# A change to a kernel

A Trainium2 kernel in raw Bass. Each change is traced through the code before it is run; then its result is given, and at the end why.

## The inputs

From the reference program:

~~~python
D_MODEL = 1024
BATCH = 1
SEQ = 1024
DEPTH = 1
N_MLA_HEADS = 4
MLA_NOPE_DIM = 64
MLA_ROPE_DIM = 32
MLA_QK_DIM = MLA_NOPE_DIM + MLA_ROPE_DIM
MLA_V_DIM = 64
MLA_Q_RANK = 384
MLA_KV_RANK = 256
MLA_WIDTH = N_MLA_HEADS * MLA_V_DIM
N_FOX_HEADS = 4
FOX_HEAD_DIM = 64
FOX_WIDTH = N_FOX_HEADS * FOX_HEAD_DIM
FOX_FORGET_BIAS_INIT = 3.0
S5_GROUPS = 16
S5_GROUP_CH = 16
S5_STATE = 64
S5_WIDTH = S5_GROUPS * S5_GROUP_CH
N_BRANCHES = 3
BRANCH_WIDTH = 256
D_FF = 2816
CONV_WIDTH = 3
Q_BLOCK = 128
ROPE_THETA = 10000.0
NORM_EPS = 1e-6
NEG_INF = -1e30
IN_WIDTHS = (MLA_Q_RANK, MLA_KV_RANK, MLA_ROPE_DIM,
             FOX_WIDTH, FOX_WIDTH, FOX_WIDTH, N_FOX_HEADS,
             S5_WIDTH, N_BRANCHES * D_MODEL)
D_IN = sum(IN_WIDTHS)
kernel_name = "hybrid_mla_fox_s5_gated_trunk"
~~~

The reference program's inputs, by name, type and shape:

~~~text
x: float32 [1, 1024, 1024]
positions: int32 [1, 1024]
attn_norm_g: float32 [1, 1024]
w_in: float32 [1, 1024, 4772]
q_lat_norm_g: float32 [1, 384]
w_uq: float32 [1, 384, 4, 96]
kv_lat_norm_g: float32 [1, 256]
w_ukv: float32 [1, 256, 4, 128]
mla_q_norm_g: float32 [1, 96]
mla_k_norm_g: float32 [1, 96]
fox_q_norm_g: float32 [1, 64]
fox_k_norm_g: float32 [1, 64]
fox_f_bias: float32 [1, 4]
s5_lambda_re: float32 [1, 16, 64]
s5_lambda_im: float32 [1, 16, 64]
s5_b_re: float32 [1, 16, 64, 16]
s5_b_im: float32 [1, 16, 64, 16]
s5_c_re: float32 [1, 16, 16, 64]
s5_c_im: float32 [1, 16, 16, 64]
s5_d: float32 [1, 16, 16]
s5_log_step: float32 [1, 16]
s5_w_glu: float32 [1, 256, 256]
s5_b_glu: float32 [1, 256]
w_branch: float32 [1, 3, 256, 1024]
w_out: float32 [1, 1024, 1024]
ffn_norm_g: float32 [1, 1024]
w_up: float32 [1, 1024, 5632]
ffn_conv_w: float32 [1, 3, 5632]
w_down: float32 [1, 2816, 1024]
~~~

## The kernel

This version passes the check below. Parts that the changes do not touch are left out, as marked.

~~~python
from contextlib import ExitStack
import math
import numpy as np
import concourse.bass as bass
from concourse import mybir
F32 = mybir.dt.float32
F32R = mybir.dt.float32r
BF16 = mybir.dt.bfloat16
I32 = mybir.dt.int32
ALU = mybir.AluOpType
ACT = mybir.ActivationFunctionType
AX = mybir.AxisListType
P = 128
T, D, KD = 1024, 1024, 8
TT = T // P
BANK = 512
Q_RANK, KV_RANK = 384, 256
H, NOPE, ROPE = 4, 64, 32
QK = NOPE + ROPE
VD = 64
FH, FD = 4, 64
GR, GC, ST = 16, 16, 64
# ... lines 23 to 25 left out
EPS = 1e-6
# ... lines 27 to 31 left out
C_F = C_FQ + 768
C_U = C_F + FH
# ... lines 34 to 53 left out
def cols(tensor, off, *dims):
    n = math.prod(dims)
    ap = tensor[:, off:off + n]
    if len(dims) == 1:
        return ap
    names = "abcd"[:len(dims)]
    return ap.rearrange(f"p ({' '.join(names)}) -> p {' '.join(names)}",
                        **{k: v for k, v in zip(names[1:], dims[1:])})
def setup(nc, ctx, ins):
# ... lines 63 to 76 left out
    m.R = m.sb("split_arena", [P, RW], F32R)
    r_at = nc.sbuf_base - 4 * RW
    m.F = m.sb("plain_arena", [P, FW], F32)
    f_at = nc.sbuf_base - 4 * FW
    def plain_in_r(name, off, n):
        return nc.alloc_sbuf_tensor_at(name, [P, n], F32, offset=r_at + 4 * off)[:]
    def split_in_f(name, off, n):
        return nc.alloc_sbuf_tensor_at(name, [P, n], F32R, offset=f_at + 4 * off)[:]
    m.plain_in_r, m.split_in_f = plain_in_r, split_in_f
# ... lines 86 to 89 left out
    m.vecs = m.sb("vecs", [P, 3 * P])
# ... lines 91 to 101 left out
    m.dve_step, m.pool_step = (Chain(ctx.enter_context(nc.semaphore(n))) for n in ("dve_step", "pool_step"))
# ... lines 103 to 105 left out
    m.scr_act = nc.dram_tensor("scr_act", (FF // P, P, T), F32, kind="Internal").ap()
    m.scr_lat = nc.dram_tensor("scr_lat", (P, TT * 672), F32, kind="Internal").ap()
# ... lines 108 to 110 left out
class NormAndTurn:
# ... lines 112 to 114 left out
        self.sq_done, self.ms_done, self.rstd_done, self.scaled, self.turned, self.hi_done, self.done = (
            m.sem(f"{tag}_{n}") for n in ("sq", "ms", "rstd", "scaled", "turned", "hi", "lo"))
        self.ssq, self.rstd, self.expo = m.stat[:, 0:TT], m.stat[:, 8:8 + TT], m.stat[:, 16:16 + TT]
# ... lines 118 to 146 left out
    def turn(self, pe, fills):
        for n in fills:
            half, k = divmod(n, KD)
            if k == 0:
                pe.wait_ge(self.scaled, 4 * half + 4)
# ... lines 152 to 163 left out
    def lo(self, dve, fills):
        for n in fills:
            half, k = divmod(n, KD)
            cut = slice(half * BANK, (half + 1) * BANK)
# ... lines 168 to 170 left out
def stage_load_norm_project(m):
    nc = m.nc
# ... lines 173 to 199 stand in the diff
    w_hi_done, w_lo_done, prod, out_act, out_dve = (m.sem(n) for n in ("pw_hi", "pw_lo", "p_prod", "p_act", "p_dve"))
    m.lat_out, m.u_out = m.sem("lat_out"), m.sem("u_out")
    lat_ssq, lat_expo, lat_rstd = m.stat[:, 24:40], m.stat[:, 40:56], m.statb[:, 0:2 * TT]
    lat_parts = ((0, Q_RANK), (Q_RANK, Q_RANK + KV_RANK))
    lat_sq, lat_ms, lat_rstd_done, lat_normed = (m.sem(f"p_lat_{n}") for n in ("sq", "ms", "rstd", "normed"))
# ... lines 205 to 209 left out
    pair_mm, pair_copied, pair_added, b_sums, sums_made, sum_hi, sum_lo = (
        m.sem(f"pair_{n}") for n in ("mm", "copied", "added", "b_sums", "sums_made", "sum_hi", "sum_lo"))
    def part(a, tokens, inner):
# ... lines 213 to 224 left out
        return 8 * (1, 7, 6, 5).index(j) + 2 * t + 2
    def adds(block, t=3):
# ... lines 227 to 238 stand in the diff
        return sum(len(pieces(i // TT, i % TT)) for i in range(n % 2, n + 1, 2))
    LAST = (nch - 1) * TT
# ... lines 241 to 246 stand in the diff
    z, e, den, s1, s2, acc, tot, pre, cum, ez, half_power = (cols(m.F, 17008 + 32 * i, TT, FH) for i in range(11))
    ones, upper = m.cidx[:, 0:P], m.vecs[:, 0:P]
    fb, flat = m.rowg[:, 320:324], lambda a: a.rearrange("p t h -> p (t h)")
    sq_done, ms_done, rstd_done, fox_const, z_done, e_done, log_done, sum_done = (
        m.sem(f"fox_{n}") for n in ("sq", "ms", "rstd", "const", "z", "e", "log", "sum"))
    scaled = m.fox_scaled = m.sem("fox_scaled")
    m.fox_bias = m.sem("fox_bias")
    m.fox_gain = [m.colv[:, 155 + i:156 + i] for i in range(2)]
    m.prod_all = lambda eng: eng.wait_ge(prod, tiles)
    m.gate_fill = GateFill(m, GATE_PLAN)
# ... lines 257 to 264 stand in the diff
        for i in range(4):
            sp.dma_start(nrm.rows[:, i, :], m.ins["x"][0, i * P:(i + 1) * P, :]).then_inc(x_in[i], 16)
        n = chunks[0][1]
        for (a, b), done in zip(FIRST, first_in):
            sp.dma_start(raw[0][:, a:b, 0:n], w_src[:, a:b, 0:n]).then_inc(done, 16)
# ... lines 270 to 272 left out
        at = 0
# ... lines 274 to 277 left out
        for i, v in enumerate((m.ins["fox_q_norm_g"], m.ins["fox_k_norm_g"])):
            sp.dma_start(m.colv[0:FD, 155 + i:156 + i], v[0].rearrange("(d o) -> d o", o=1)).then_inc(row_in, 16)
# ... lines 280 to 288 left out
        sp.wait_ge(w_lo_done, b_split(2))
# ... lines 290 to 307 stand in the diff
        m.pool_step(nc.gpsimd.memset(m.ident[:], 0.0))
        m.pool_step(nc.gpsimd.affine_select(out=m.ident[:], in_=m.ident[:], compare_op=ALU.not_equal, fill=1.0,
                                            base=0, pattern=[[-1, P]], channel_multiplier=1))
        m.pool_step(nc.gpsimd.tensor_copy(m.identb[:], m.ident[:]))
        m.pool_step(nc.gpsimd.memset(m.maskb[:], 0.0))
        nc.gpsimd.affine_select(out=m.maskb[:], in_=m.maskb[:], compare_op=ALU.is_ge, fill=NEG,
                                base=0, pattern=[[-1, P]], channel_multiplier=1).then_inc(const, 1)
        pool.wait_ge(const, 1)
        nrm.powers(pool)
        m.pool_step(nc.gpsimd.memset(lat_expo, -0.5))
        pool.wait_ge(vec_turned, 1)
        for i in range(2):
            ssq_part, expo_part, rstd_part = (a.rearrange("p (n t) -> p n t", n=2)[:, :, 4 * i:4 * i + 4] for a in (lat_ssq, lat_expo, lat_rstd))
            pool.wait_ge(lat_ms, i + 1)
            nc.gpsimd.tensor_tensor(rstd_part, ssq_part, expo_part, ALU.pow).then_inc(lat_rstd_done, 1)
        pool.wait_ge(w_lo_done, b_split(6))
        m.pool_step(nc.gpsimd.memset(flat(half_power), -0.5))
# ... lines 325 to 340 stand in the diff
        pe.wait_ge(vec_in, 96)
        for j in range(CONV):
            nc.tensor.transpose(m.ps[:, 5, j * P:j * P + 44], m.vecs[0:44, j * P:(j + 1) * P], m.ident[0:44, 0:44])
        nc.tensor.transpose(m.ps[:, 5, 3 * P:3 * P + 67], m.vecs[0:67, 0:P], m.ident[0:67, 0:67]).then_inc(vec_turned, 1)
        def product(c, t, k, bank):
            width = chunks[c][1]
            hi, lo = (a[:, k, t * P:(t + 1) * P] for a in (m.h_hi, m.h_lo))
            wh, wl = w_hi[c % 2][:, k, 0:width], w_lo[c % 2][:, k, 0:width]
# ... lines 349 to 356 left out
        for half in range(2):
# ... lines 358 to 391 left out
        for t in range(TT):
# ... lines 393 to 397 left out
            for k in range(KD):
                if t == 0 and k % HALF == 0:
                    pe.wait_ge(w_lo_done, b_split(6) + 1 + k // HALF)
# ... lines 401 to 406 left out
        pe.wait_ge(out_act, copied(LAST + 4))
        pe.wait_ge(out_dve, copied(LAST + 5))
    def scalar(act):
# ... lines 410 to 412 left out
        at = 44
        for v in (m.ins["attn_norm_g"], m.ins["ffn_norm_g"], m.ins["q_lat_norm_g"], m.ins["kv_lat_norm_g"], m.ins["s5_b_glu"]):
            n = v.shape[1] // P
            act.dma_start(m.vecs[at:at + n, 0:P], v[0].rearrange("(r c) -> r c", c=P)).then_inc(vec_in, 16)
            at += n
        def split(c, half):
            if c == 0:
                act.wait_ge(raw_in[1], 16)
                src = raw[1]
# ... lines 422 to 428 stand in the diff
                act.wait_ge(raw_in[RAW_OF[n]], {0: 16, 1: 32, 6: 16}[n])
# ... lines 430 to 433 left out
            nc.scalar.activation(b_hi[1 - n % 2], quarter[RAW_OF[n]], ACT.Copy).then_inc(w_hi_done, 1)
        def sum_high(z, made, after, parts):
            act.wait_ge(sums_made, made)
            act.wait_ge(*after)
            for to, src in parts:
                nc.scalar.activation(to, src, ACT.Copy).then_inc(sum_hi, 1)
        def copy_block(j, tokens, half):
            for t in range(4):
                act.wait_ge(pair_mm, mm_of(j, t))
                for to, first, width in pair_pieces(half, 4 * tokens + t):
                    nc.scalar.activation(to, m.ps[:, PAIR_BANK[j] + t, first:first + width], ACT.Copy).then_inc(pair_copied, 1)
                yield
        def split_first(i):
            (a, b), n = FIRST[i], chunks[0][1]
            act.wait_ge(first_in[i], 16)
            nc.scalar.activation(w_hi[0][:, a:b, 0:n], raw[0][:, a:b, 0:n], ACT.Copy).then_inc(w_hi_done, 1)
        def lat_squares(t):
            act.wait_ge((out_act, out_dve)[t % 2], copied(t))
            act.wait_ge(pair_added, adds((t // 4, 0), t % 4))
            for i, (a, b) in enumerate(lat_parts):
# ... lines 454 to 466 stand in the diff
        split_first(0)
# ... lines 468 to 485 left out
        def pair():
# ... lines 487 to 508 left out
            for t in range(4):
                next(p5)
                if t < 3:
# ... lines 512 to 518 stand in the diff
            if n % 2 == 0:
# ... lines 520 to 544 stand in the diff
            step(V.tensor_tensor(s1, e, den, ALU.mult))
            step(V.tensor_tensor(s2, s1, s1, ALU.mult))
            step(V.tensor_scalar(acc, s2, 2.0 / 17, 2.0 / 15, ALU.mult, ALU.add))
            for k in (13, 11, 9, 7, 5, 3, 1):
                step(V.tensor_tensor(acc, acc, s2, ALU.mult))
                step(V.tensor_scalar(acc, acc, 2.0 / k, None, ALU.add))
            step(V.tensor_tensor(acc, acc, s1, ALU.mult))
            V.scalar_tensor_tensor(out=z, in0=z, scalar=0.0, in1=acc, op0=ALU.min, op1=ALU.subtract).then_inc(log_done, 1)
        def forget_sums():
# ... lines 554 to 559 left out
            q_hi, q_lo = (a[:, :, 0:FH, FD + 2 * FH + i] for i, a in ((0, aug_r), (1, m.aug)))
            k_hi, k_lo = (a[:, :, FH, FD + i:FD + 2 * FH:2] for i, a in ((0, aug_r), (1, m.aug)))
            step(V.tensor_copy(q_hi, cum))
# ... lines 563 to 582 stand in the diff
            dve.wait_ge(w_hi_done, b_split(n))
            V.tensor_tensor(b_lo[1 - n % 2], quarter[RAW_OF[n]], f32(b_hi[1 - n % 2]), ALU.subtract).then_inc(w_lo_done, 1)
        def b_sum(n, to, x, y, op):
            if n:
                dve.wait_ge(b_sums, n)
            V.tensor_tensor(quarter[to], quarter[x], quarter[y], op).then_inc(b_sums, 1)
        a11, a12, a21, a22 = ([f32(part(a, t, i)) for a in (m.h_hi, m.h_lo)] for t in range(2) for i in range(2))
        def first_sum():
            dve.wait_ge(nrm.done, 2 * KD)
            for cut, to in ((slice(0, 2), spare), (slice(2, 4), s_sum[1][:, 2:4])):
                step(V.tensor_tensor(to, a11[0][:, cut], a21[0][:, cut], ALU.subtract))
                step(V.tensor_tensor(to, to, a11[1][:, cut], ALU.add))
                ins = V.tensor_tensor(to, to, a21[1][:, cut], ALU.subtract)
# ... lines 596 to 636 left out
        def pair():
# ... lines 638 to 667 left out
            split(1, 0), split(1, 1)
            add_block(5, 1, 1, 3, 5)
# ... lines 670 to 677 stand in the diff
            nc.vector.tensor_tensor(w_lo[0][:, a:b, 0:n], raw[0][:, a:b, 0:n], f32(w_hi[0][:, a:b, 0:n]), ALU.subtract).then_inc(w_lo_done, 1)
        def norms(first, last):
            nrm.mean(dve, first)
            for i in range(first, last):
# ... lines 682 to 687 stand in the diff
        nc.vector.tensor_copy(m.colv[:, 132:155], m.ps[:, 5, 3 * P + 44:3 * P + 67]).then_inc(vec_done, 1)
# ... lines 689 to 711 left out
        for n in range(tiles):
            if n == 4:
                nrm.lo(dve, range(KD + 4, 2 * KD))
                first_sum()
                dve.wait_ge(raw_in[1], 48)
# ... lines 717 to 750 stand in the diff
class GateFill:
    PER_HALF = 3 * KD
    def __init__(self, m, plan):
# ... lines 754 to 756 left out
        at = 2 * KD * T
        self.raw, self.stage = cols(m.F, 17920, KD, P), cols(m.F, 17408, BANK)
        at += 12 * T
        self.w_hi = [cols(m.R, at + 2 * i * T, KD, P) for i in range(2)]
        self.w_lo = [cols(m.R, at + (2 * i + 1) * T, KD, P) for i in range(2)]
        self.w_in, self.hi, self.lo, self.half_mm, self.out, self.stored = (
            m.lasting_sem(f"gate_{n}") for n in ("w_in", "hi", "lo", "mm", "out", "stored"))
        self.at = {"pe": 0, "act": 0}
        self.copied = self.split = self.loaded = self.saved = 0
        self.w_src = m.ins["w_in"][0].rearrange("(k p) n -> p k n", p=P)
    def load(self, sp):
        u, self.loaded = self.loaded, self.loaded + 1
        if u < self.count:
            d, n = divmod(u, 3)
            if u:
                sp.wait_ge(self.lo, u)
            sp.dma_start(self.raw, self.w_src[:, :, C_G + n * D + d * P:C_G + n * D + (d + 1) * P]).then_inc(self.w_in, 16)
# ... lines 774 to 785 left out
    def tensor(self, pe, n):
        m, nc = self.m, self.m.nc
        for i in range(self.at["pe"], self.at["pe"] + n):
# ... lines 789 to 797 left out
            src = (m.h_hi, m.h_lo, m.h_hi)[which]
# ... lines 799 to 830 left out
    def gpsimd(self, pool, n):
        for u in range(self.split, min(self.split + n, self.count)):
            pool.wait_ge(self.hi, u + 1)
            self.m.nc.gpsimd.tensor_tensor(self.w_lo[u % 2], self.raw, f32(self.w_hi[u % 2]), ALU.subtract).then_inc(self.lo, 1)
        self.split += n
# ... lines 836 to 846 left out
FOX_FILL = [(14, 9), (4, 11), (2, 10), (0, 12), (0, 10), (0, 6), (8, 6), (8, 10)] + LATER_HEAD * (H - 2) + LAST_HEAD
# ... lines 848 to 855 left out
PAIRS = TT // 2
# ... lines 857 to 860 left out
class Attention:
# ... lines 862 to 873 left out
        self.S = [m.ps[:, 2 * i:2 * i + 2, :].rearrange("p b n -> p (b n)") for i in range(2)]
# ... lines 875 to 880 left out
        self.at = {f: n for n, f in enumerate(fills)}
# ... lines 882 to 885 left out
        which = {3: ("q", h + 1, 0), 5: ("q", h + 1, 1), 6: ("k", h + 1, 0), 7: ("k", h + 1, 1)}
# ... lines 887 to 904 left out
    def turn(self, pe, f):
# ... lines 906 to 913 left out
        else:
# ... lines 915 to 919 left out
            src = self.q_of if what == "q" else self.k_of
# ... lines 921 to 930 left out
        S = self.S[s % 2]
# ... lines 932 to 939 left out
    def values(self, pe, n):
# ... lines 941 to 950 left out
        last = 2 * p + 1
        for j in range(last + 1):
            tiles, to = (slice(first, second + 1, second - first), o) if j < last else (slice(second, second + 1), o[:, 1:2, :])
# ... lines 954 to 992 left out
    def place(self, f):
# ... lines 994 to 998 left out
        what, h, half = x
        to = self.q_t if what == "q" else self.k_t
# ... lines 1001 to 1011 left out
        (hi, _), src = self.place(f)
        gain = self.gain["qk".index(x[0])] if self.gain and x[0] in "qk" else 1.0
        self.m.nc.scalar.activation(hi, src, ACT.Copy, scale=gain).then_inc(self.hi, 1)
# ... lines 1015 to 1025 left out
        h, half = divmod(g, 2)
# ... lines 1027 to 1030 left out
        h, half, main, other = self.out_rows(g)
# ... lines 1032 to 1036 left out
        h, half, _, _ = self.out_rows(g)
# ... lines 1038 to 1079 left out
        S, least, mask = self.S[b][:, 0:keys], self.nmax[:, b:b + 1], self.mask_of(s)
# ... lines 1081 to 1087 left out
        V = self.m.nc.vector
# ... lines 1089 to 1093 left out
        (hi, lo), src = self.place(f)
        dve.wait_ge(self.hi, f + 1)
        what = self.fills[f][0]
        if self.gain and what in "qk":
# ... lines 1098 to 1102 left out
        h, half, main, _ = self.out_rows(g)
# ... lines 1104 to 1107 left out
        h, half, _, _ = self.out_rows(g)
# ... lines 1109 to 1112 left out
    def vector(self, dve, between=lambda dve: None, second=lambda what: None):
        for f in self.first_fills():
            self.split_lo(dve, f)
        between(dve)
        self.maximum(dve, 0)
        self.maximum(dve, 1)
        second("q")
        for s in range(ATT_STEPS + 1):
            h, i = divmod(s, TT)
            last = h + 1 >= H
            if s < ATT_STEPS:
                self.norm(dve, s)
            if i == 7 and not last:
                self.maximum(dve, s + 1)
            if s:
                for f in self.fills_of("p", s - 1):
                    self.split_lo(dve, f)
            if self.later:
                self.later(dve, s, True)
            if s + 2 < ATT_STEPS and i != 6:
                self.maximum(dve, s + 2)
            if s == 0:
                second("k")
            if s < ATT_STEPS:
                for f in self.qk_fills(s):
                    self.split_lo(dve, f)
            if s % 4 == 1 and s > 4:
                self.out_sum(dve, s // 4 - 1)
            if s % 4 == 2 and s > 4:
                self.out_lo(dve, s // 4 - 1)
            if self.later:
                self.later(dve, s, False)
        g = ATT_STEPS // 4 - 1
        self.out_sum(dve, g)
        self.out_lo(dve, g)
class PairedScores(Attention):
# ... lines 1149 to 1181 left out
        keys, at = (i + 1) * P, slice(i * P, (i + 1) * P)
        S = self.S[s % 2]
# ... lines 1184 to 1195 left out
        cut, bank = slice(x[2] * BANK, (x[2] + 1) * BANK), self.m.ps[:, 4 + f % 2, :]
# ... lines 1197 to 1209 left out
        (hi, _), src = self.place(f)
        gain = self.gain_of(f, KR if x[0] == "q" else FD)
        self.m.nc.scalar.activation(hi, src, ACT.Copy, scale=gain).then_inc(self.hi, 1)
# ... lines 1213 to 1222 left out
        (hi, lo), src = self.place(f)
# ... lines 1224 to 1226 left out
    def copy_q(self, pool, h, half):
        cut = slice(half * BANK, (half + 1) * BANK)
        pool.wait_ge(self.hi, self.at["q", h, half] + 1)
        self.m.nc.gpsimd.tensor_copy(self.q_both[0:FD, cut], f32(self.q_high[0:FD, cut])).then_inc(self.q_copied, 1)
def stage_fox(m):
    nc = m.nc
    aug = m.aug
    W0 = 2 * KD * T
    q_t = [cols(m.R, W0 + i * T, T) for i in range(2)]
    vv = [cols(m.R, W0 + 4 * T + h * T, TT, 2 * VD) for h in range(H)]
    k_t = [cols(m.R, W0 + 10 * T + i * T, T) for i in range(2)]
# ... lines 1238 to 1240 left out
    m.br_hi = cols(m.R, W0, 6, T)
    m.br_lo = cols(m.R, W0 + 6 * T, 6, T)
# ... lines 1243 to 1250 stand in the diff
        pe.wait_ge(v_lo, h + 1)
    fill = m.gate_fill
    bias_turned, bias_in_place = m.sem("fox_bias_turned"), m.sem("fox_bias_in_place")
    att = PairedScores(m, q_t, k_t, bias_in_place, vv, q_t, k_t, p_buf, pt, osum, 1, ready, fill, FOX_FILL, m.fox_gain, v_ready)
    att.mask_rows = ((2, m.bf16_in_r("fox_mask", W0 + 3 * T + BANK, T)),)
    bias_rows = m.ps[0:KR - FD, 1:3, :].rearrange("p b n -> p (b n)")
    att.first_bias = lambda act: bias_copy(act, 0)
    def sync(sp):
        fill.store(sp, 0)
        fill.load(sp)
        fill.store(sp, 1)
# ... lines 1262 to 1268 stand in the diff
            hi, lo = value_halves(vv, h)
            pool.wait_ge(v_hi, h + 1)
            nc.gpsimd.tensor_tensor(lo, fv[:, :, h, :], f32(hi), ALU.subtract).then_inc(v_lo, 1)
        made = OPENING[1]
        for s in range(ATT_STEPS):
            ahead, behind = FOX_FILL[s]
            made += ahead
            for f in att.qk_fills(s):
                what, h, half = att.fills[f]
                if what == "q":
                    fill.gpsimd(pool, min(FOX_UNITS + 1, fill.begun(made)) - fill.split)
                    att.copy_q(pool, h, half)
            made += behind
        fill.gpsimd(pool, FOX_UNITS + 1 - fill.split)
    def bias_copy(act, half):
        act.wait_ge(bias_turned, 1)
        cut = slice(half * BANK, (half + 1) * BANK)
        nc.scalar.activation(k_t[1][FD:KR, cut], bias_rows[:, cut], ACT.Copy).then_inc(bias_in_place, 1)
# ... lines 1287 to 1293 left out
    def scalar(act):
        att.scalar(act, second_bias, values)
        fill.copy_made(act)
    def tensor(pe):
        pe.wait_ge(m.fox_bias, 2)
        pe.wait_ge(m.fox_aug_ready, 1)
        for t in range(TT):
            tr = nc.tensor.transpose(m.ps[0:KR - FD, 1 + t // 4, t % 4 * P:(t % 4 + 1) * P], aug[:, t, FH, FD:KR], m.ident[:])
# ... lines 1302 to 1308 stand in the diff
PI_A = 6.28125
# ... lines 1310 to 1313 left out
def reduced(nc, step, ang, turns, absang):
    V = nc.vector
    step(V.tensor_scalar(turns, ang, 1.0 / TWO_PI, ROUND, ALU.mult, ALU.add))
    step(V.tensor_scalar(turns, turns, ROUND, None, ALU.subtract))
    for part in (PI_A, PI_B, PI_C):
        step(V.scalar_tensor_tensor(out=ang, in0=turns, scalar=-part, in1=ang, op0=ALU.mult, op1=ALU.add))
    step(V.tensor_scalar(ang, ang, PI32, -PI32, ALU.min, ALU.max))
    step(V.scalar_tensor_tensor(out=absang, in0=ang, scalar=-1.0, in1=ang, op0=ALU.mult, op1=ALU.min))
    return V.tensor_scalar(absang, absang, math.pi / 2, None, ALU.add)
def stage_mla(m, proj, fox, fox_att):
    nc = m.nc
    past_scope, past = m.held_by, m.scope()
    lat = cols(m.F, 0, TT, 672)
    W0 = 2 * KD * T
# ... lines 1328 to 1331 left out
    w_lo = [cols(m.split_in_f(f"mla_w_lo{i}", at, r * n), 0, r, n) for i, (at, r, n) in enumerate(((15360, 3, H * QK), (16512, 1, 512), (6608, 1, 512)))]
    w_hi = [cols(m.R, W0 + 10 * T, 3, H * QK)] + [cols(m.R, W0 + at, 1, H * 2 * NOPE) for at in (7 * T, 7 * T + 512)]
# ... lines 1334 to 1353 left out
    rstd = m.stat[:, 0:64].rearrange("p (f n t h) -> p f n t h", f=2, n=2, h=H)
    gq, gk = m.rowg[:, 0:QK], m.rowg[:, QK:2 * QK]
    lat_in, w_in, pos_in, const, pos_t, ms_done, rstd_done, ang_done, rope_done, w_hi_done, w_lo_done, filled, lat_hi_done, lat_lo_done, q_prod, kv_prod, q_out, kv_out, k_out, v_hi, prep = (
# ... lines 1357 to 1372 left out
    def scale(which, h, half, V=nc.vector, step=m.dve_step):
        a, g = ((k, gk), (q, gq))[which]
        if half is None:
            x, r = a[:, :, h, :].rearrange("p (f t) d -> p f t d", f=2), rstd[:, :, which, :, h].unsqueeze(3).to_broadcast([P, 2, PAIRS, QK])
            tiles = slice(0, TT)
        else:
            tiles = slice(PAIRS * half, PAIRS * (half + 1))
# ... lines 1380 to 1383 left out
    def rope(which, h, tiles, sn, cs, tmp, V=nc.vector, step=m.dve_step):
# ... lines 1385 to 1398 left out
        for which in (1, 0):
# ... lines 1400 to 1408 left out
        for h, which, turned in LATER[s]:
# ... lines 1410 to 1415 left out
    att = Attention(m, "mlaa", QK, lambda h, t: q[:, t, h, :], lambda h, t: k[:, t, h, :],
                    vv, q_t, k_t, p_buf, pt, osum, 0, ready, fill, MLA_FILL, gain, None, m.statb, rows_ready, later)
    att.mask_rows = ((2, m.bf16_in_r("mla_mask0", W0 + BANK, T)), (2 * TT, m.bf16_in_r("mla_mask1", W0 + T + BANK, T)))
# ... lines 1419 to 1427 left out
    def lat_cut(f):
        return slice(f % 2 * BANK, (f % 2 + 1) * BANK)
    flat_lat = lat.rearrange("p a b -> p (a b)")
    EARLY = 6 * 672
    def load_lat(sp, late):
        part = slice(EARLY, TT * 672) if late else slice(0, EARLY)
        sp.dma_start(flat_lat[:, part], m.scr_lat[:, part]).then_inc(lat_in, 16)
    def load_values_w(sp, r):
        sp.dma_start(w_raw[1 + r][:, 0, :], m.ins["w_ukv"][0, r * P:(r + 1) * P].rearrange("p h d -> p (h d)")).then_inc((w_in, last_w_in)[r], 16)
# ... lines 1437 to 1443 stand in the diff
        fill.sync(sp, 1)
# ... lines 1445 to 1467 left out
    def gpsimd(pool):
        proj.gpsimd(pool)
        fox.gpsimd(pool)
        fill.gpsimd(pool, 1)
        pool.wait_ge(fox_att.o_lo, FH)
        nc.gpsimd.memset(expo, -0.5).then_inc(const, 1)
        for j, f in enumerate(INV_FREQ):
            nc.gpsimd.memset(inv_freq[:, j:j + 1], f).then_inc(const, 1)
        pool.wait_ge(const, 1 + len(INV_FREQ))
        fill.gpsimd(pool, 1)
        pool.wait_ge(ms_done, 1)
        nc.gpsimd.tensor_tensor(m.stat[:, 0:32], m.stat[:, 0:32], expo, ALU.pow).then_inc(rstd_done, 1)
        pool.wait_ge(ms_done, 2)
        by_head, power = (a.rearrange("p (c h) -> p c h", h=H) for a in (m.stat[:, 32:64], expo))
        nc.gpsimd.tensor_tensor(by_head[:, :, 0:1], by_head[:, :, 0:1], power[:, :, 0:1], ALU.pow).then_inc(rstd_done, 1)
        m.pool_step.on(pool)
        pool.wait_ge(q_prod, TT)
        att.make_mask(pool, 0)
        pool.wait_ge(prep, 1)
        fill.gpsimd(pool, 1)
        nc.gpsimd.tensor_tensor(by_head[:, :, 1:H], by_head[:, :, 1:H], power[:, :, 1:H], ALU.pow).then_inc(rstd_done, 1)
        pool.wait_ge(att.normed, 2)
        fill.gpsimd(pool, 1)
        m.pool_step.on(pool)
        pool.wait_ge(rstd_done, 3)
        pool.wait_ge(k_out, 3)
        pool.wait_ge(q_out, TT)
        for h in range(2, H):
            later_head(pool, h)
            fill.gpsimd(pool, 1)
        pool.wait_ge(att.pv, PAIRS)
        att.make_mask(pool, 1)
        fill.gpsimd(pool, MLA_UNITS - 4 - (H - 2))
# ... lines 1501 to 1589 left out
    def vector(dve):
        proj.vector(dve)
        fox.vector(dve)
        step = m.dve_step.on(dve)
        V = nc.vector
# ... lines 1595 to 1623 left out
        def square_sums(t):
# ... lines 1625 to 1628 left out
            if at == PAIRS - 1:
                dve.wait_ge(sq_read, 2 * t + 2)
                part = kr_ssq[:, half * PAIRS:(half + 1) * PAIRS].unsqueeze(2).to_broadcast([P, PAIRS, H])
                step(V.tensor_tensor(sums[half][:, 0], sums[half][:, 0], part, ALU.add))
                part = m.stat[:, 32 * half:32 * half + 32]
# ... lines 1634 to 1648 left out
        def first_head(which, half):
            tiles = slice(PAIRS * half, PAIRS * (half + 1))
# ... lines 1651 to 1668 left out
def s5(m, past, mla_att):
# ... lines 1670 to 1692 left out
    at = [16640]
# ... lines 1694 to 1756 left out
    def gpsimd(pool):
        pool.wait_ge(m.s5_rows_in, 48)
        pool.wait_ge(mla_att.o_lo, H)
        nc.gpsimd.iota(ki.bitcast(I32), pattern=[[1, 9]], base=0, channel_multiplier=0).then_inc(s["cst"], 1)
        nc.gpsimd.iota(cidx.bitcast(I32), pattern=[[1, NCH]], base=0, channel_multiplier=0).then_inc(s["cst"], 1)
        pool.wait_ge(s["cst"], 2)
        nc.gpsimd.tensor_copy(ki, ki.bitcast(I32)).then_inc(s["cst"], 1)
        fill.gpsimd(pool, 1)
        pool.wait_ge(s["row_t"], 1)
        nc.gpsimd.tensor_copy(cidx_keep, cidx.bitcast(I32)).then_inc(s["cst"], 1)
        pool.wait_ge(s["u_in"], 16 * CH)
        pool.wait_ge(s["ang9"], 2)
        nc.gpsimd.tensor_copy(u, u_steps.rearrange("p s g h -> p g s h")).then_inc(s["u_sorted"], 1)
        fill.gpsimd(pool, S5_UNITS - 2)
# ... lines 1771 to 1817 left out
        I = m.ident
# ... lines 1819 to 1896 left out
    def vector(dve):
        step = m.dve_step.on(dve)
        V = nc.vector
# ... lines 1900 to 1975 left out
        for n, f in enumerate(BANK_ORDER):
            dve.wait_ge(s["k_ps"], 2 * (n // 2 + 1))
            o = kk[:, groups_of(f), :]
            src = ps[:, f, :].rearrange("p (g n) -> p g n", g=4)
# ... lines 1980 to 2035 left out
class UpProjection:
# ... lines 2037 to 2040 left out
    PAIRS = FF // P
# ... lines 2042 to 2051 left out
        self.raw = [cols(m.F, 16896, 2, 2, HK, P), cols(m.plain_in_r("up_raw1", 28672, 2 * T), 0, 2, 2, HK, P)]
# ... lines 2053 to 2066 left out
        self.src = m.ins["w_up"][0].rearrange("(h k p) n -> p h k n", p=P, h=2)
# ... lines 2068 to 2070 left out
    def load(self, sp, i):
        for g in range(2):
            at = g * FF + i * P
            sp.dma_start(self.raw[i % 2][:, g], self.src[:, :, :, at:at + P]).then_inc(self.w_in[i % 2], 16)
# ... lines 2075 to 2077 left out
    def plain(self, j, i):
        raw = self.raw[i % 2]
# ... lines 2080 to 2114 left out
        at = 44 * j + g * self.PAIRS + i
# ... lines 2116 to 2132 left out
    def weight_sums_first(self, dve, i):
        V, raw = self.m.nc.vector, self.raw[i % 2]
# ... lines 2135 to 2138 left out
        V.scalar_tensor_tensor(out=self.s[0], in0=raw[:, 1, 0], scalar=-1.0, in1=raw[:, 1, 1], op0=ALU.mult, op1=ALU.subtract).then_inc(self.s_done[1], 1)
        dve.wait_ge(self.s_done[1], i + 1)
        V.scalar_tensor_tensor(out=self.s[1], in0=self.s[0], scalar=-1.0, in1=raw[:, 0, 0], op0=ALU.mult, op1=ALU.subtract).then_inc(self.s_done[2], 1)
    def weight_sums_second(self, dve, i):
        V, raw = self.m.nc.vector, self.raw[i % 2]
# ... lines 2144 to 2167 left out
        V = self.m.nc.vector
        dve.wait_ge((self.scaled_g, self.scaled_v)[g], i + 1)
        V.scalar_tensor_tensor(out=c[:, 1:], in0=up[:, 0:T - 1], scalar=self.tap(1, g, i), in1=c[:, 1:], op0=ALU.mult, op1=ALU.add).then_inc(self.mid, 1)
        self.mids += 1
        dve.wait_ge(self.mid, self.mids)
        V.scalar_tensor_tensor(out=c[:, 2:], in0=up[:, 0:T - 2], scalar=self.tap(0, g, i), in1=c[:, 2:], op0=ALU.mult,
                               op1=ALU.add).then_inc((self.conv_g, self.conv_v)[g], 1)
# ... lines 2175 to 2195 left out
class DownProjection:
    ORDER = (2, 1, 7, 6, 4, 5, 3)
    HF = FF // P // 2
# ... lines 2199 to 2203 left out
    EARLY = 4
    F0 = RW
    def __init__(self, m, up, row_trips):
# ... lines 2207 to 2210 left out
        H = self.HF * BANK
        self.at = {"a21": 0, "b12": H, "b22": 2 * H, "a11": 3 * H, "b11": 4 * H, "a22": 5 * H}
# ... lines 2213 to 2217 left out
        self.hi, self.lo, self.mm, self.summed, self.copied, self.added, self.last, self.saved = (
            m.sem(f"down_{n}") for n in ("hi", "lo", "mm", "summed", "copied", "added", "last", "saved"))
        order = [x for n in range(self.STEPS) for x in self.sums_at(n)]
        self.made = {x: n + 1 for n, x in enumerate(order)}
    def sums_at(self, n):
        HF, C = self.HF, self.CHUNKS
        out = []
        for what, first, per, count in (("s3", 19, 2, C), ("t3", 20, 2, C), ("t2", 28, 2, C), ("s2", 29, 2, C), ("t4", 41, 1, HF),
                                        ("s1", 50, 2, C), ("t1", 51, 2, C), ("s4", 63, 1, HF)):
# ... lines 2227 to 2236 left out
        at = {x: y + k * BANK for x, y in self.at.items()}
# ... lines 2238 to 2259 left out
        to = self.all[:, self.slot(j, k):self.slot(j, k) + BANK]
# ... lines 2261 to 2264 left out
        src = self.m.scr_act[f][:, 0:BANK] if features else self.m.ins["w_down"][0, f * P:(f + 1) * P, 0:BANK]
# ... lines 2266 to 2272 left out
        to = [self.chunk(name, c)[:, 0:n * BANK].rearrange("p (f n) -> p f n", n=BANK) for name in ("a21", "b12")]
# ... lines 2274 to 2276 left out
        half, other = int(name[1 if name[0] == "b" else 2]) - 1, int(name[2 if name[0] == "b" else 1]) - 1
        f, n = half * self.HF + 2 * c, min(2, self.HF - 2 * c)
        cut = slice(other * BANK, (other + 1) * BANK)
# ... lines 2280 to 2305 left out
        to = self.m.ins["out"][0, r * BANK:(r + 1) * BANK, c * BANK:(c + 1) * BANK].rearrange("(t p) n -> p t n", p=P)
# ... lines 2307 to 2342 left out
    def sum(self, dve, what, c):
        V, Q = self.m.nc.vector, self.chunk
        last = min(2 * c + 1, self.HF - 1)
        if what == "s3":
            dve.wait_ge(self.res_in[c], 16 + 80)
            dve.wait_ge(self.lo, self.step_of(1, last) + 1)
            ins = V.tensor_tensor(Q("a11", c), Q("a11", c), Q("a21", c), ALU.subtract)
        elif what == "t3":
            dve.wait_ge(self.res_in[c], 16 + 80)
            ins = V.tensor_tensor(Q("b12", c), Q("b22", c), Q("b12", c), ALU.subtract)
        elif what == "t2":
            dve.wait_ge(self.summed, self.made["t3", c])
            dve.wait_ge(self.lo, self.step_of(1, last) + 1)
            ins = V.tensor_tensor(Q("b11", c), Q("b12", c), Q("b11", c), ALU.add)
        elif what == "s2":
            dve.wait_ge(self.res_in[c], 16 + 96)
            dve.wait_ge(self.lo, self.step_of(7, last) + 1)
            ins = V.tensor_tensor(Q("a11", c), Q("a22", c), Q("a11", c), ALU.subtract)
# ... lines 2361 to 2415 left out
    def step(self, pe, n):
        nc, HF, FT = self.m.nc, self.HF, 2 * self.HF
        j, k = self.ORDER[n // HF], n % HF
        if k == 0:
            if j == 2:
                pe.wait_ge(self.up.c12, FT - 1)
                pe.wait_ge(self.up.c11, FT - 1)
            elif j == 1:
                pe.wait_ge(self.up.c11, FT)
                pe.wait_ge(self.up.c21, FT)
                pe.wait_ge(self.up.c12, FT)
            elif j in (7, 4):
                pe.wait_ge(self.copied, {7: 2, 4: 4}[j])
            else:
                pe.wait_ge(self.added, {6: 4, 5: 6, 3: 10}[j])
        pe.wait_ge(self.lo, n + 1)
        i = self.pair(n)[1]
        (a_hi, b_hi), (a_lo, b_lo) = ((h[n % 3][:, i, :], h[n % 3][:, 1 - i, :]) for h in (self.hi_of, self.lo_of))
        for t in range(4):
            cut = slice(t * P, (t + 1) * P)
            o = self.m.ps[:, self.BANKS[j][t], :]
            nc.tensor.matmul(o, a_hi[:, cut], b_hi, start=(k == 0 and j in self.OPENS), stop=False, skip_group_check=True)
            nc.tensor.matmul(o, a_hi[:, cut], b_lo, start=False, stop=False, skip_group_check=True)
            mm = nc.tensor.matmul(o, a_lo[:, cut], b_hi, start=False, stop=(k == HF - 1), skip_group_check=True)
            if n == self.STEPS - 1:
                mm.then_inc(self.last, 1)
            elif t == 3:
                mm.then_inc(self.mm, 1)
# ... lines 2444 to 2453 left out
    raw = [cols(m.F, at, 2, P) for at in (8192, 8448, 17920)]
    READY = 3
    part = [cols(m.F, 10752 + i * T, T) for i in range(NB)]
# ... lines 2457 to 2463 left out
    w_hi = [cols(m.R, at, 2, P) for at in w_at]
    w_lo = [cols(m.R, at + 2 * P, 2, P) for at in w_at]
# ... lines 2466 to 3121 left out
~~~

## The check

Each version is built for the chip and then run in the instruction-level simulator with its race detector on. The run must end, and the outputs must be finite and agree with the reference within bounds. A version can fail by a data race, a semaphore race, a deadlock, NaN or inf, wrong values, a read of memory that it has not written, or a refusal by the build. The simulator fills memory that was never written with NaN and refuses most reads of bytes that still belong to an earlier tile.

## Change 1, to the kernel above

~~~diff
--- before.py
+++ after.py
@@ -173,27 +173,29 @@
     vec_in, row_in, vec_turned, vec_done, const = (m.sem(n) for n in ("vec_in", "row_in", "vec_turned", "vec_done", "const"))
     nrm = NormAndTurn(m, "attn", m.g_attn, lambda i: cols(m.R, 31744, D), cols(m.F, 0, TT, D))
     x_in = [m.sem(f"x_in{i}") for i in range(TT)]
-    chunks = [(0, 428), (852, 424)]
-    PAIR = (428, 1276)
-    NW, PW = 428, 424
+    chunks = [(0, 420), (C_U, GR * GC)]
+    PAIR = (420, 932)
+    NW, PW, UW = 420, BANK, GR * GC
+    ROW = 448
     HALF = KD // 2
     m.lat = cols(m.F, 0, TT, 672)
     m.fqk = cols(m.F, 5376, TT, 512)
     m.fvf = cols(m.F, 5376 + 4096, TT, 260)
     m.u = cols(m.F, 11552, TT, GR * GC)
-    RAW_AT = (13600, 13600 + HALF * NW, 13600 + 2 * HALF * NW)
-    raw = [cols(m.F, at, HALF, n) for at, n in zip(RAW_AT, (NW, NW, PW))]
+    RAW_AT = (13600, 15648, 11552)
+    raw = [cols(m.F, at, HALF, NW) for at in RAW_AT[:2]]
+    raw_u = [cols(m.F, at, HALF, UW) for at in RAW_AT[:2]]
     quarter = [cols(m.F, at, HALF, PW) for at in RAW_AT]
     W0 = 2 * KD * T
     S_AT = (W0, W0 + 2 * HALF * BANK)
     B_AT = (S_AT[1] + 2 * HALF * BANK, S_AT[1] + 2 * HALF * BANK + 2 * HALF * PW)
-    SPARE = 31744
     s_hi, s_lo = ([cols(m.R, at + e * HALF * BANK, HALF, BANK) for at in S_AT] for e in range(2))
     s_sum = [cols(m.plain_in_r(f"pair_sum{i}", at + HALF * BANK, HALF * BANK), 0, HALF, BANK) for i, at in enumerate(S_AT)]
-    spare = cols(m.plain_in_r("pair_spare", SPARE, 2 * BANK), 0, 2, BANK)
+    spare = cols(m.F, 17696, 2, BANK)
+    lat_junk = m.vecs[:, P:3 * P].bitcast(BF16)
     b_hi, b_lo = ([cols(m.R, at + e * HALF * PW, HALF, PW) for at in B_AT] for e in range(2))
-    w_hi = [cols(m.R, W0, KD, NW), cols(m.R, S_AT[0], KD, PW)]
-    w_lo = [cols(m.R, W0 + KD * NW, KD, NW), cols(m.R, B_AT[0], KD, PW)]
+    w_hi = [cols(m.R, W0, KD, ROW)[:, :, 0:NW], cols(m.R, S_AT[0], KD, UW)]
+    w_lo = [cols(m.R, W0 + KD * ROW, KD, ROW)[:, :, 0:NW], cols(m.R, B_AT[0], KD, UW)]
     raw_in = [m.sem(f"pw_in{i}") for i in range(3)]
     FIRST = ((0, 1), (1, 2), (2, 4))
     first_in = [m.sem(f"pw_first_in{i}") for i in range(len(FIRST))]
@@ -227,12 +229,12 @@
         return 8 * ((0, 0), (1, 0), (1, 1), (0, 1)).index(block) + 2 * t + 2
     def pair_pieces(half, t):
         if half == 0:
-            return [(m.lat[:, t, 428:672], 0, 244), (m.fqk[:, t, 0:180], 244, 180)]
-        return [(m.fvf[:, t, 92:260], 0, 168), (m.u[:, t, :], 168, 256)]
+            return [(m.lat[:, t, 420:672], 0, 252), (m.fqk[:, t, 0:260], 252, 260)]
+        return [(m.fqk[:, t, 260:512], 0, 252), (m.fvf[:, t, :], 252, 260)]
     def pieces(c, t):
         if c == 0:
-            return [(m.lat[:, t, 0:428], 0, 428)]
-        return [(m.fqk[:, t, 180:512], 0, 332), (m.fvf[:, t, 0:92], 332, 92)]
+            return [(m.lat[:, t, 0:420], 0, 420)]
+        return [(m.u[:, t, :], 0, UW)]
     nch = len(chunks)
     tiles = nch * TT
     def copied(n):
@@ -241,6 +243,7 @@
     m.aug = cols(m.F, 0, TT, 2 * FH, KR)
     aug_r = cols(m.split_in_f("fox_aug", 0, TT * 2 * FH * KR), 0, TT, 2 * FH, KR)
     aug_ready = m.sem("fox_aug_ready")
+    FOX_ORDER = (4, 5, 6, 7, 0, 1, 2, 3)
     ndim = 2 * FH
     sq = [cols(m.plain_in_r(f"fox_sq{i}", 31744 + i * BANK, BANK), 0, ndim, FD) for i in range(2)]
     ssq, rstd = m.stat[:, 0:TT * ndim], m.statb[:, 0:TT * ndim]
@@ -257,8 +260,12 @@
     def sync(sp):
         def weights(c, half):
             first, n = chunks[c]
-            to = (raw, quarter)[c][half]
+            to = (raw, raw_u)[c][half]
             sp.dma_start(to, w_src[:, HALF * half:HALF * half + HALF, first:first + n]).then_inc(raw_in[half], 16)
+        def store_lat(half):
+            sp.wait_ge(lat_normed, TT * (half + 1))
+            cut = slice(half * TT // 2 * 672, (half + 1) * TT // 2 * 672)
+            sp.dma_start(m.scr_lat[:, cut], m.lat[:, 4 * half:4 * half + 4, :].rearrange("p a b -> p (a b)")).then_inc(m.lat_out, 16)
         def load_quarter(inner, half, place):
             first = PAIR[half]
             sp.dma_start(quarter[place], w_src[:, HALF * inner:HALF * inner + HALF, first:first + PW]).then_inc(raw_in[place], 16)
@@ -290,18 +297,20 @@
         load_quarter(1, 0, 1)
         sp.wait_ge(w_lo_done, b_split(4))
         weights(1, 1)
+        store_lat(0)
         sp.wait_ge(w_lo_done, b_split(5))
         weights(1, 0)
         sp.wait_ge(w_lo_done, b_split(6))
         m.gate_fill.load(sp)
-        sp.wait_ge(lat_normed, 2 * TT)
-        sp.dma_start(m.scr_lat, m.lat.rearrange("p a b -> p (a b)")).then_inc(m.lat_out, 16)
-        sp.wait_ge(pair_added, adds((0, 1)))
+        store_lat(1)
+        m.gate_fill.load(sp)
+        sp.wait_ge(out_act, copied(tiles - 2))
+        sp.wait_ge(out_dve, copied(tiles - 1))
         sp.dma_start(m.scr_u.rearrange("(t p) c -> p t c", p=P), m.u).then_inc(m.u_out, 16)
-        m.gate_fill.load(sp)
-    def fox_power(pool, t):
+    def fox_power(pool, n):
+        t = FOX_ORDER[n]
         at = slice(t * ndim, (t + 1) * ndim)
-        pool.wait_ge(ms_done, t + 1)
+        pool.wait_ge(ms_done, n + 1)
         nc.gpsimd.tensor_tensor(rstd[:, at], ssq[:, at], flat(half_power)[:, 0:ndim], ALU.pow).then_inc(rstd_done, 1)
     def gpsimd(pool):
         m.pool_step.on(pool)
@@ -325,16 +334,17 @@
         m.pool_step(nc.gpsimd.memset(ones, 1.0))
         nc.gpsimd.affine_select(out=upper, in_=ones, compare_op=ALU.is_ge, fill=0.0, base=0,
                                 pattern=[[1, P]], channel_multiplier=-1).then_inc(fox_const, 1)
-        pool.wait_ge(m.lat_out, 16)
+        for n in range(4):
+            fox_power(pool, n)
+        m.gate_fill.gpsimd(pool, 1)
+        pool.wait_ge(m.lat_out, 32)
         nc.gpsimd.memset(m.aug[:, :, FH, FD + 2 * FH:KR], 1.0).then_inc(aug_ready, 1)
         nc.gpsimd.memset(m.aug[:, :, 0:FH, FD:FD + 2 * FH], 0.0).then_inc(aug_ready, 1)
         pool.wait_ge(aug_ready, 2)
         for h in range(FH):
             nc.gpsimd.memset(m.aug[:, :, h, FD + 2 * h:FD + 2 * h + 2], 1.0).then_inc(aug_ready, 1)
-        for t in range(TT - 1):
-            fox_power(pool, t)
-            if t == 3:
-                m.gate_fill.gpsimd(pool, 1)
+        for n in range(4, TT):
+            fox_power(pool, n)
     def tensor(pe):
         pe.wait_ge(const, 1)
         nrm.keep_busy(WARM)
@@ -422,7 +432,7 @@
             else:
                 act.wait_ge(raw_in[half], (32, 80)[half])
                 act.wait_ge(pair_mm, mm_of(5))
-                src = quarter[half]
+                src = raw_u[half]
             nc.scalar.activation(w_hi[c][:, HALF * half:HALF * half + HALF, :], src, ACT.Copy).then_inc(w_hi_done, 1)
         def split_b(n):
             if n in (0, 1, 6):
@@ -454,13 +464,14 @@
                 n = 2 * t + i
                 if n:
                     act.wait_ge(lat_sq, n)
-                nc.scalar.activation(cols(m.R, 31360, b - a), m.lat[:, t, a:b], ACT.Square,
+                nc.scalar.activation(lat_junk[:, 0:b - a], m.lat[:, t, a:b], ACT.Square,
                                      accum_out=lat_ssq[:, i * TT + t:i * TT + t + 1]).then_inc(lat_sq, 1)
-        def fox_square(t):
-            act.wait_ge((out_act, out_dve)[t % 2], copied(LAST + t))
-            if t >= 2:
-                act.wait_ge(ms_done, t - 1)
-            nc.scalar.activation(sq[t % 2].rearrange("p g d -> p (g d)"), m.fqk[:, t, :], ACT.Square).then_inc(sq_done, 1)
+        def fox_square(n):
+            t = FOX_ORDER[n]
+            act.wait_ge(pair_added, adds((t // 4, 1), t % 4))
+            if n >= 2:
+                act.wait_ge(ms_done, n - 1)
+            nc.scalar.activation(sq[n % 2].rearrange("p g d -> p (g d)"), m.fqk[:, t, :], ACT.Square).then_inc(sq_done, 1)
         for i in range(4):
             act.wait_ge(x_in[i], 16)
             nrm.square(act, i)
@@ -512,7 +523,10 @@
                     lat_squares(4 + t)
             split(1, 0), split(1, 1)
             lat_squares(7)
-            act.wait_ge(pair_added, adds((0, 1)))
+            for n in range(4):
+                fox_square(n)
+            act.wait_ge(z_done, 1)
+            nc.scalar.activation(e, ez, ACT.Exp).then_inc(e_done, 1)
         for n in range(tiles):
             if n == 4:
                 nrm.hi(act, range(KD + 4, 2 * KD))
@@ -520,25 +534,23 @@
                 act.wait_ge(prod, n + 1)
                 for to, first, width in pieces(n // TT, n % TT):
                     nc.scalar.activation(to, m.ps[:, 4 + n % 4, first:first + width], ACT.Copy).then_inc(out_act, 1)
-            if n == LAST:
-                act.wait_ge(z_done, 1)
-                nc.scalar.activation(e, ez, ACT.Exp).then_inc(e_done, 1)
-            if n >= LAST:
-                fox_square(n - LAST)
-            if n == tiles - 6:
+            if LAST <= n < LAST + 4:
+                fox_square(n - LAST + 4)
+            if n == LAST + 1:
                 m.gate_fill.split_hi(act, 0)
             if n == TT - 1:
                 pair()
     def vector(dve):
         step = m.dve_step.on(dve)
         V = nc.vector
-        def forget_logs():
+        def forget_gates():
             dve.wait_ge(row_in, 144)
             dve.wait_ge(pair_added, adds((0, 1)))
             step(V.memset(m.colv[FD:KR, 155:156], 1.0))
             step(V.tensor_scalar(m.colv[0:FD, 155:156], m.colv[0:FD, 155:156], float(FD) ** -0.5, None, ALU.mult))
             step(V.tensor_tensor(z, m.fvf[:, :, 256:260], fb.unsqueeze(1).to_broadcast([P, TT, FH]), ALU.add))
             V.scalar_tensor_tensor(out=ez, in0=z, scalar=-1.0, in1=z, op0=ALU.mult, op1=ALU.min).then_inc(z_done, 1)
+        def forget_logs():
             dve.wait_ge(e_done, 1)
             step(V.tensor_scalar(den, e, 2.0, None, ALU.add))
             step(V.reciprocal(den, den))
@@ -563,20 +575,22 @@
             step(V.tensor_scalar(k_hi, cum, -1.0, None, ALU.mult))
             V.tensor_tensor(q_lo, cum, f32(q_hi), ALU.subtract).then_inc(m.fox_bias, 1)
             V.scalar_tensor_tensor(out=k_lo, in0=cum, scalar=-1.0, in1=f32(k_hi), op0=ALU.mult, op1=ALU.subtract).then_inc(m.fox_bias, 1)
-        def fox_sums(t):
+        def fox_sums(n):
+            t = FOX_ORDER[n]
             part = ssq[:, t * ndim:(t + 1) * ndim]
-            dve.wait_ge(sq_done, t + 1)
-            step(V.tensor_reduce(part, sq[t % 2], AX.X, ALU.add))
+            dve.wait_ge(sq_done, n + 1)
+            step(V.tensor_reduce(part, sq[n % 2], AX.X, ALU.add))
             V.tensor_scalar(part, part, 1.0 / FD, EPS, ALU.mult, ALU.add).then_inc(ms_done, 1)
-        def fox_scale(t):
-            dve.wait_ge(rstd_done, t + 1)
-            if t == 0:
-                dve.wait_ge(m.lat_out, 16)
+        def fox_scale(n):
+            t = FOX_ORDER[n]
+            dve.wait_ge(rstd_done, n + 1)
+            if n == 0:
+                dve.wait_ge(m.lat_out, 32)
             V.tensor_tensor(m.aug[:, t, :, 0:FD], m.fqk[:, t, :].rearrange("p (g d) -> p g d", d=FD),
                             rstd[:, t * ndim:(t + 1) * ndim].unsqueeze(2).to_broadcast([P, ndim, FD]), ALU.mult).then_inc(scaled, 1)
         def split(c, half):
             dve.wait_ge(w_hi_done, FIRST_SPLITS if c == 0 else b_split(6) + 1 + half)
-            src = raw[1] if c == 0 else quarter[half]
+            src = raw[1] if c == 0 else raw_u[half]
             cut = slice(HALF * half, HALF * half + HALF)
             V.tensor_tensor(w_lo[c][:, cut, :], src, f32(w_hi[c][:, cut, :]), ALU.subtract).then_inc(w_lo_done, 1)
         def split_b(n):
@@ -670,8 +684,14 @@
             lat_means(1)
             add_block(3, 0, 1, 0, 5)
             lat_scales(1)
+            fox_sums(0)
             for t in range(1, 4):
                 add_block(3, 0, 1, t, 5)
+                if t < 3:
+                    fox_sums(t)
+            forget_gates()
+            fox_sums(3)
+            forget_logs()
         def split_first(i):
             (a, b), n = FIRST[i], chunks[0][1]
             dve.wait_ge(w_hi_done, i + 1)
@@ -682,6 +702,8 @@
                 if i + 1 < last:
                     nrm.mean(dve, i + 1)
                 nrm.scale(dve, i)
+        SUMS_AT = {LAST: (4,), LAST + 2: (5, 6), LAST + 4: (7,)}
+        SCALES_AT = {LAST + 2: (0, 1), LAST + 4: (2, 3, 4), LAST + 6: (5, 6, 7)}
         norms(0, 2)
         dve.wait_ge(vec_turned, 1)
         nc.vector.tensor_copy(m.conv_w, m.ps[:, 5, 0:3 * P].rearrange("p (j c) -> p j c", j=CONV)[:, :, 0:44]).then_inc(vec_done, 1)
@@ -717,34 +739,20 @@
                 dve.wait_ge(raw_in[2], 16)
                 b_sum(0, 1, 2, 1, ALU.subtract)
                 b_sum(1, 0, 1, 0, ALU.add)
-            if n > LAST:
-                fox_sums(n - LAST - 1)
-            if n > LAST + 1:
-                fox_scale(n - LAST - 2)
+            if n in SUMS_AT:
+                for i in SUMS_AT[n]:
+                    fox_sums(i)
+            if n in SCALES_AT:
+                for i in SCALES_AT[n]:
+                    fox_scale(i)
             if n % 2 == 1:
                 dve.wait_ge(prod, n + 1)
                 for to, first, width in pieces(n // TT, n % TT):
                     nc.vector.tensor_copy(to, m.ps[:, 4 + n % 4, first:first + width]).then_inc(out_dve, 1)
             if n == TT - 1:
                 pair()
-            if n == LAST:
-                forget_logs()
             if n == LAST + 5:
                 forget_sums()
-        fox_scale(TT - 2)
-    def fox_sums_last(dve):
-        t = TT - 1
-        last = ssq[:, t * ndim:(t + 1) * ndim]
-        dve.wait_ge(sq_done, TT)
-        m.dve_step(nc.vector.tensor_reduce(last, sq[t % 2], AX.X, ALU.add))
-        nc.vector.tensor_scalar(last, last, 1.0 / FD, EPS, ALU.mult, ALU.add).then_inc(ms_done, 1)
-    def fox_scale_last(dve):
-        t = TT - 1
-        dve.wait_ge(rstd_done, TT)
-        nc.vector.tensor_tensor(m.aug[:, t, :, 0:FD], m.fqk[:, t, :].rearrange("p (g d) -> p g d", d=FD),
-                                rstd[:, t * ndim:(t + 1) * ndim].unsqueeze(2).to_broadcast([P, ndim, FD]), ALU.mult).then_inc(scaled, 1)
-    m.fox_last_sums, m.fox_last_scale = fox_sums_last, fox_scale_last
-    m.fox_last_power = lambda pool: fox_power(pool, TT - 1)
     m.fox_aug_ready = aug_ready
     return Programs(scalar, vector, tensor, gpsimd, sync)
 WARM, BUSY = 14, (0, 2, 5, 2, 5)
@@ -1243,8 +1251,8 @@
     v_hi, v_lo = m.sem("fox_v_hi"), m.sem("fox_v_lo")
     fv = m.fvf[:, :, 0:H * VD].rearrange("p j (h d) -> p j h d", h=H)
     def ready(pe, what, half):
-        pe.wait_ge(m.fox_scaled, 4 * half + 4)
         if half == 0:
+            pe.wait_ge(m.fox_scaled, TT)
             pe.wait_ge(m.fox_bias, 2)
             pe.wait_ge(m.fox_aug_ready, 2 + FH)
     def v_ready(pe, h):
@@ -1262,7 +1270,6 @@
         fill.sync(sp, FOX_UNITS - 2)
     def gpsimd(pool):
         att.copy_q(pool, 0, 0)
-        m.fox_last_power(pool)
         att.make_mask(pool, 0)
         pool.wait_ge(m.fox_scaled, TT)
         for h in range(H):
@@ -1302,7 +1309,7 @@
         tr.then_inc(bias_turned, 1)
         att.tensor(pe)
     def vector(dve):
-        att.vector(dve, m.fox_last_sums, lambda what: m.fox_last_scale(dve) if what == "q" else None)
+        att.vector(dve)
     return Programs(scalar, vector, tensor, gpsimd, sync), att
 INV_FREQ = [float(f) for f in (np.float32(10000.0) ** (-np.arange(0, ROPE, 2, dtype=np.float32) / np.float32(ROPE)))]
 TWO_PI = 2 * math.pi
@@ -1437,7 +1444,7 @@
     def sync(sp):
         proj.sync(sp)
         fox.sync(sp)
-        sp.wait_ge(m.lat_out, 16)
+        sp.wait_ge(m.lat_out, 32)
         sp.wait_ge(fox_att.turned, fox_att.at["k", H - 1, 1] + 1)
         load_lat(sp, 0)
         sp.dma_start(pos_i.bitcast(I32)[0:TT, :], m.ins["positions"][0].rearrange("(i p) -> i p", p=P)).then_inc(pos_in, 16)
~~~

### Trace

**Step 1. The hunks, in order.**
- Chunk plan: `chunks` becomes (0,420) and (1444,256). `PAIR` becomes (420,932), `PW` 512 and `ROW` 448. `RAW_AT`, `quarter`, `B_AT`, `spare`, `lat_junk`, `w_hi` and `w_lo` move.
- `pair_pieces` and `pieces` are re-cut.
- `FOX_ORDER` is added.
- `sync`: `weights` uses `raw_u`, and `store_lat` runs in two halves, so `m.lat_out` reaches 32. The `scr_u` store waits for `out_act` and `out_dve`.
- `gpsimd`: four `fox_power` calls precede the `lat_out` wait.
- ACT: the chunk 1 split reads `raw_u`, the latent squares write `lat_junk`, and `fox_square` follows `FOX_ORDER` with a `pair_added` wait. Four squares and the Exp move into `pair()`, replacing `act.wait_ge(pair_added, adds((0, 1)))`.
- DVE: `forget_gates` is split off; sums and scales run in batches; the `fox_*_last` functions go.
- Fox stage: `ready`, `gpsimd` and `vector` drop the last-tile hooks. MLA: the `lat_out` wait becomes 32.

**Step 2. Do the column cuts cover the projection?** 0..420 goes to lat. 420..932 gives lat 420..672 (252) plus fqk 0..260 (260), which is 512. 932..1444 gives fqk 260..512 (252) plus fvf 260, again 512. 1444..1700 is u. `C_U` is 672+768+4 = 1444. Every output column is written once, and 512 fp32 values fill one bank exactly.

**Step 3. Plain arena.** `quarter` is 4×512 = 2048 words, at 13600..15648, 15648..17696 and 11552..13600. The third lies on `m.u`, which is now written only by chunk 1 copies, after the pair. `raw_u` takes 13600..14624 and 15648..16672. The fox scalars at 17008..17360 lie inside quarter[1], but not inside `raw_u`. Pool's `half_power` memset follows `pool.wait_ge(w_lo_done, b_split(6))`, after the quarter splits. `spare` is 17696..18720 and meets the gate's stage and raw (17408..18944). The gate load waits for the same `b_split(6)`; `spare`'s later readers are left out, so that point is not decided here.

**Step 4. `lat_junk`.** 256 fp32 columns of `m.vecs` give 512 bf16, enough for 384. The PE transposes reading `m.vecs` precede the products whose results the latent squares wait for, and the Trainium skill's TensorE page says matmuls start and complete in program order. `upper` uses columns 0..128 only, so it is disjoint.

**Step 5. Split arena.** W0 = 16384. `w_hi[0]` spans 16384..19968 and `w_lo[0]` 19968..23552. `first_sum` writes `s_sum[1][:,2:4]` at 20480+2048+1024 = 23552..24576, so `ROW` 448 just fits. `S_AT` is 16384 and 20480. `B_AT` is 24576 and 28672. Thus `b_hi[1]` is 28672..30720 and `b_lo[1]` is 30720..32768. With `PW` 424 the B area ended at 27968+3392 = 31360.

The unchanged `sq` line places `fox_sq0` at 31744..32256 and `fox_sq1` at 32256..32768. These are exactly `b_lo[1][:, 2, :]` and `b_lo[1][:, 3, :]`. Are all reads of `b_lo[1]` finished before a fox square writes there?

**Step 6. Who reads `b_lo[1]` last?** `split_b(n)` writes `b_hi[1 - n % 2]` and `b_lo[1 - n % 2]`, so n = 6 uses slot 1. Splits 0, 1 and 6 take unsummed quarters (`if n in (0, 1, 6)`). The sums here and the named products (1, 7, 6, 5, 3) are Winograd's. Its products 1, 2 and 3 take unsummed B blocks, and product 3 takes B22.

Block order is `((0, 0), (1, 0), (1, 1), (0, 1))`. The printed DVE calls are `add_block(5, 1, 1, 3, 5)` and then `add_block(3, 0, 1, t, 5)`. Product 3 therefore comes last and uses split 6, in slot 1. This agrees with chunk 1's split, which overwrites slots S[0] and B[0] after only `act.wait_ge(pair_mm, mm_of(5))`: product 5 has n = 5 and slot 0. The matmul lines of the pair are left out, but these lines fix the slot.

**Step 7. What orders `fox_square` after product 3?** By hand for n = 0: t = 4. The wait is `pair_added >= adds((1, 1), 0)` = 8·2+0+2 = 18, reached by additions of product 5. `sq[0]` needs no `ms_done` wait for n < 2. For n = 1: t = 5 and the wait is 20, again product 5.

Earlier on the ACT queue, `split(1, 0), split(1, 1)` need `mm_of(5)`, and `lat_squares(7)` needs `adds((1, 0), 3)` = 16. None needs a product 3 matmul. DVE's increments to 18 and 20 come before `add_block(3, 0, 1, 0, 5)`, so no transitive order arises from them.

The removed `act.wait_ge(pair_added, adds((0, 1)))` required 8·3+6+2 = 32, which includes product 3's additions for all four tiles. It stood after `lat_squares(7)` and would have ordered these writes. Nothing printed replaces it.

**Step 8. Is there an overlap in time?** After product 5, PE still has four tiles of product 3, each with contraction blocks k = 0..3 and low-half terms reading `b_lo[1]`. ACT needs two 1024-element copies and the latent squares before `fox_square(0)`. For n = 2, `ms_done >= 1` follows `fox_sums(0)`, which follows only product 3's first tile; tiles 1 to 3 still read k = 2 and 3. The write is unordered with PE's reads, and its timing makes corruption of fqk columns 260.. and the forget gates plausible as well.

**Step 9. Remaining places.** `fox_power(n)` waits `ms_done >= n+1`, and `fox_sums(n)` waits `sq_done >= n+1`; both use the same `FOX_ORDER`. `SUMS_AT` covers 4..7 and `SCALES_AT` 0..7. All scales come before DVE's loop ends, so `ready` can reach `m.fox_scaled` 8. `store_lat` gives 16+16 = 32, matching all three waits. Exp waits `z_done`, which DVE raises in `forget_gates` before its fourth sum; ACT's fourth square needs `ms_done >= 2`, already raised. No cycle appears.

**Step 10. Forecast.** The fault met first is the enlarged `b_lo[1]` sharing 31744..32768 with `fox_sq`, together with the removed wait. ACT would write there while TensorE may still read it for product 3, and the race detector should report this before wrong values are compared. The residual doubt is the left-out pair lines.

Verdict before the run: it fails with a data race (chance of passing: 10 in 100).

### Result

The version failed with a data race.

~~~text
RaceCondition: Single-core race (core 0)
WRITE(fox_sq0_52) without proper synchronization with prior op READ(split_arena) which is PE instruction #596, but this WRITE is only synchronized with PE instructions through #576.
Prior Instruction I-8154 :  PE Matmult out=[dt.float32@ps_set+2560:[[4096, 128], [1, 512]]] in=[dt.float32r@split_arena_set+31744:[[32768, 128], [1, 512]], dt.float32r@split_arena_set+21632:[[32768, 128], [1, 128]]] start_tensor_calc=False stop_tensor_calc=False tile_size=(128, 128) tile_position=(0, 0) 
Current Instruction I-1109 : ACT Activation wait:S[pair_added]>=18 out=[dt.float32@fox_sq0_52_set:[[512, 128], [1, 512]]] in=[dt.float32@plain_arena_set+7424:[[18944, 128], [1, 512]], 0, 1, 0] func=ActivationFunctionType.Square  update:S[fox_sq]++1
~~~

## Trying a fix

Step 7 found it: fox_sq0_52 at 31744, written by I-1109 after S[pair_added]>=18, meets I-8154, PE #596, reading split_arena+31744, b_lo[1][:, 2, :]; ACT is synchronized only through #576. The squares need words that product 5's end already frees.

~~~diff
--- before.py
+++ after.py
@@ -246,5 +246,5 @@
     FOX_ORDER = (4, 5, 6, 7, 0, 1, 2, 3)
     ndim = 2 * FH
-    sq = [cols(m.plain_in_r(f"fox_sq{i}", 31744 + i * BANK, BANK), 0, ndim, FD) for i in range(2)]
+    sq = [cols(m.plain_in_r(f"fox_sq{i}", S_AT[0] + KD * UW + i * BANK, BANK), 0, ndim, FD) for i in range(2)]
     ssq, rstd = m.stat[:, 0:TT * ndim], m.statb[:, 0:TT * ndim]
     z, e, den, s1, s2, acc, tot, pre, cum, ez, half_power = (cols(m.F, 17008 + 32 * i, TT, FH) for i in range(11))
~~~

The squares move to 18432..19456, after w_hi[1]. The passing kernel's chunk 1 split wrote those words after the same mm_of(5) wait, which precedes fox_square on ACT. Product 3 reads slot 1 of S and B. Restoring the 32-count wait instead would deadlock against DVE's fox_sums(0). The left-out placement of fox's p_buf and spare's unseen readers leave risk, though scores wait for all scales. Chance of passing: 77 in 100.

The patched version passed the check.

The pass confirms that moving `sq` to 18432..19456 cures the fault: the squares leave the words that product 3 reads, with no wait added and nothing of the change given up. The fears about `p_buf` and `spare` did not come true in the check; the patched version was not run on a chip. Another mend would keep the address, wait for `adds((0, 1))` in ACT before the squares, and move DVE's sums behind product 3's additions, at the cost of that overlap.

## Why change 1 failed

The rule is the message's: a write must be ordered after earlier reads of its words. Here either moving the write to words that an existing wait has freed, or a wait for product 3, meets it. In the kernel before the change, the B area ended at 31360, below the squares, and ACT waited for `adds((0, 1))` first. The Trainium skill's architecture page calls unsynced concurrent access a real hazard, so a chip could multiply by squares in place of weights (not run).

The trace in hindsight. The forecast was right, by the true cause. Steps 5 and 7 decided it, and both hold: the shared address and the missing order are the ones in the message. Step 6 inferred from call order, with the pair's matmul lines left out, that product 3 reads slot 1; the message bears this out. Step 3 left the readers of `spare` open: the patched version keeps that placement and passes, which settles it for the check only. Step 9's finding of no cycle agrees with that pass. Step 8's corruption of values was not observed, since the race ended the run. The trace named no second fault, and none showed.

To carry over. When a change widens a buffer in a hand-placed arena or moves work earlier, recompute the end of every widened slice against each unchanged fixed offset, and check which reads a removed wait had covered.
